# A change to a kernel

A Trainium2 kernel in raw Bass. Each change is traced through the code before it is run; then its result is given, and at the end why.

## The inputs

From the reference program:

~~~python
D_MODEL = 1024
BATCH = 1
SEQ = 1024
DEPTH = 1
HEAD_DIM = 64
N_ATTN_HEADS = 12
ATTN_WIDTH = N_ATTN_HEADS * HEAD_DIM
CONV_CHANNELS = D_MODEL // 4
MIX_WIDTH = ATTN_WIDTH + CONV_CHANNELS
IN_WIDTH = 3 * ATTN_WIDTH + 2 * CONV_CHANNELS
CONV_WIDTH = 31
DILATED_BRANCHES = ((128, 1), (512, 4), (2048, 16))
ATTN_BLOCK = 128
ROPE_THETA = 500000.0
ROPE_DIM = HEAD_DIM // 4
N_EXPERTS = 32
TOP_K = 4
D_FF = D_MODEL
SWIGLU_LIMIT = 7.0
SWIGLU_ALPHA = 1.702
MOE_BLOCK = 128
PLE_DIM = 256
NORM_EPS = 1e-6
kernel_name = "hymba_dilated_conformer_moe_ple_layer"
_drawn_inputs = setup_inputs
def setup_inputs(seed: int = 0) -> dict:
    key = jax.random.key(seed)
    ks = jax.random.split(key, 24)
    f32 = jnp.float32
    nrm = lambda k, shape, scale: jax.random.normal(k, shape, f32) * scale
    gain = lambda k, shape: 1.0 + 0.05 * jax.random.normal(k, shape, f32)
    x = jax.random.normal(ks[0], (BATCH, SEQ, D_MODEL), f32)
    p = jax.random.normal(ks[1], (DEPTH, BATCH, SEQ, PLE_DIM), f32)
    offsets = jax.random.randint(ks[2], (BATCH, 1), 0, 4096, dtype=jnp.int32)
    positions = offsets + jnp.arange(SEQ, dtype=jnp.int32)[None, :]
    return {
        "x": x,
        "p": p,
        "positions": positions,
        "g_mix_pre": gain(ks[3], (DEPTH, D_MODEL)),
        "w_in": nrm(ks[4], (DEPTH, D_MODEL, IN_WIDTH), D_MODEL ** -0.5),
        "w_dw": nrm(ks[5], (DEPTH, CONV_WIDTH, 1, CONV_CHANNELS), CONV_WIDTH ** -0.5),
        "b_dw": nrm(ks[6], (DEPTH, CONV_CHANNELS), 0.01),
        "g_conv_ln": gain(ks[7], (DEPTH, CONV_CHANNELS)),
        "b_conv_ln": nrm(ks[8], (DEPTH, CONV_CHANNELS), 0.01),
        "w_out": nrm(ks[9], (DEPTH, MIX_WIDTH, D_MODEL), MIX_WIDTH ** -0.5),
        "g_mix_post": gain(ks[10], (DEPTH, D_MODEL)),
        "g_ffn_pre": gain(ks[11], (DEPTH, D_MODEL)),
        "w_router": nrm(ks[12], (DEPTH, D_MODEL, N_EXPERTS), D_MODEL ** -0.5),
        "b_router": nrm(ks[13], (DEPTH, N_EXPERTS), 0.01),
        "w_gate_up": nrm(ks[14], (DEPTH, N_EXPERTS, D_MODEL, 2 * D_FF), D_MODEL ** -0.5),
        "b_gate_up": nrm(ks[15], (DEPTH, N_EXPERTS, 2 * D_FF), 0.01),
        "w_down": nrm(ks[16], (DEPTH, N_EXPERTS, D_FF, D_MODEL), D_FF ** -0.5),
        "b_down": nrm(ks[17], (DEPTH, N_EXPERTS, D_MODEL), 0.01),
        "g_ffn_post": gain(ks[18], (DEPTH, D_MODEL)),
        "w_ple": nrm(ks[19], (DEPTH, PLE_DIM, D_MODEL), PLE_DIM ** -0.5),
        "w_ple_gate": nrm(ks[20], (DEPTH, D_MODEL, D_MODEL), D_MODEL ** -0.5),
        "g_ple_post": gain(ks[21], (DEPTH, D_MODEL)),
    }
def setup_inputs(seed=0):
    import zlib
    import numpy as np
    out = dict(_drawn_inputs(seed))
    spreads = {}
    factors = {'b_gate_up': 8.0, 'b_down': 8.0}
    for name, (base, spread) in spreads.items():
        noise = np.random.default_rng([zlib.crc32(name.encode()), seed]).standard_normal(out[name].shape)
        drawn = base * np.exp(spread * noise) if base else spread * noise
        out[name] = __import__('jax').numpy.asarray(drawn.astype(out[name].dtype))
    for name, factor in factors.items():
        out[name] = (out[name] * factor).astype(out[name].dtype)
    return out
~~~

## The kernel

This version passes the check below. Parts that the changes do not touch are left out, as marked.

~~~python
from contextlib import ExitStack
import concourse.bass as bass
from concourse import mybir
P = 128
F32 = mybir.dt.float32
F32R = mybir.dt.float32r
I32 = mybir.dt.int32
U32 = mybir.dt.uint32
ALU = mybir.AluOpType
ACT = mybir.ActivationFunctionType
T = 1024
D = 1024
NT = T // P
KD = D // P
# ... lines 15 to 19 left out
TAPS = 31
TAPS_PER_PAIR = (TAPS - 1) // PAIRS
E = 32
TOPK = 4
DFF = 1024
PLE = 256
EPS = 1e-6
# ... lines 27 to 29 left out
TAIL = 32
GROUPS = P // TAIL
MAX_ITEMS = E + T * TOPK // (P + TAIL + 1)
MAX_BLOCKS = E + T * TOPK // P
# ... lines 34 to 44 left out
class Count:
    def __init__(self, start=0):
        self.start, self.n = start, 0
    def up(self, k=1):
        self.n += k
        return self.start + self.n
# ... lines 51 to 58 left out
def layer(nc, x, p_in, positions, g_mix_pre, w_in, w_dw, b_dw, g_conv_ln, b_conv_ln, w_out, g_mix_post,
# ... lines 60 to 62 left out
    with outer:
        stack = [outer]
        def sb(name, shape, dt=F32):
            return stack[-1].enter_context(nc.sbuf_tensor(name, shape, dt))
        def sem(name):
            return outer.enter_context(nc.semaphore(name))
        bank = outer.enter_context(nc.psum_tensor("bank", [P, 8, 512], F32))
        def banks(b, n=1):
            return bank[:, b:b + n, :].rearrange("p b c -> p (b c)")
        h1_dram = nc.dram_tensor("h1_scratch", (T, D), F32, kind="Internal").ap()
        u2_dram = nc.dram_tensor("u2_scratch", (T, D), F32, kind="Internal").ap()
        list_dram = nc.dram_tensor("token_list", (E * T + P, 1), I32, kind="Internal").ap()
        y_dram = nc.dram_tensor("expert_rows", (MAX_BLOCKS * P + P, D), F32, kind="Internal").ap()
# ... lines 76 to 78 left out
        ident = cst[:, 0:128]
# ... lines 80 to 84 left out
        ones = sb("ones", [P, P])
        row_of = sb("row_of", [P, NT, TOPK], I32)
        gate = sb("gate", [P, NT, TOPK])
        small = sb("small", [P, P * 8])
# ... lines 89 to 94 stand in the diff
        xall = sb("xall", [P, NT, D])
        mixT = xall
        uT = sb("uT", [P, KD, T])
# ... lines 98 to 100 left out
        wq = sb("wq", [P, KD, P])
        wk = sb("wk", [P, KD, P])
        qraw = sb("qraw", [P, T])
        rotc = sb("rotc", [P, T])
        qsw = sb("qsw", [P, T])
        qT = [sb(f"qT{i}", [P, T]) for i in range(2)]
        kT = [sb(f"kT{i}", [P, T]) for i in range(2)]
        S = [sb(f"S{i}", [P, T]) for i in range(4)]
        PT = sb("PT", [P, 2, 2, 512])
        mlog = sb("mlog", [P, T])
# ... lines 111 to 117 stand in the diff
        cvec = small[:, 400:406].rearrange("p (k c) -> p k c", k=3)
        wconv = raw[:, 0:2].rearrange("p a b c -> p (a b c)").rearrange("p (k n) -> p k n", k=KD)
        V = raw[:, 0:3].rearrange("p a b c -> p (a b c)").rearrange("p (t n) -> p t n", t=NT)
        wv = xall[:, 0:PAIRS].rearrange("p a b -> p (a b)").rearrange("p (k n) -> p k n", k=KD)
        bias_all = raw[:, 3:6].rearrange("p a b c -> p (a b c)")[0:E, 0:3 * D]
        bias_top = raw[:, 3:6].rearrange("p a b c -> p (a b c)")[0:E, 3 * D:6 * D]
# ... lines 124 to 176 left out
        ysb = sb("ysb", [P, D])
# ... lines 178 to 186 left out
        xt = sb("xt", [P, KD, TAIL])
        htail = sb("htail", [P, KD, TAIL])
# ... lines 189 to 192 left out
        gat_t = sb("gat_t", [P, 256])
        upc_t = sb("upc_t", [P, 256])
# ... lines 195 to 200 stand in the diff
        outer.enter_context(fin)
# ... lines 202 to 226 stand in the diff
        wc_in = sem("wc_in")
        tables_in = sem("tables_in")
# ... lines 229 to 235 stand in the diff
        xn_even = sem("xn_even")
# ... lines 237 to 243 stand in the diff
        conv_step = sem("conv_step")
        angle_step = sem("angle_step")
        trig_ready = sem("trig_ready")
# ... lines 247 to 253 stand in the diff
        qk_ready = sem("qk_ready")
        v_done = sem("v_done")
# ... lines 256 to 307 left out
        y_out = sem("y_out")
# ... lines 309 to 332 left out
        ytail_out = sem("ytail_out")
# ... lines 334 to 336 left out
        bias_out = sem("bias_out")
        bias_zero = sem("bias_zero")
# ... lines 339 to 358 stand in the diff
                    YROW: (MAX_BLOCKS - 1) * P}
        def read(eng, n, what):
            return eng.value_load(tab[0:1, bass.ds(n * 8 + what, 1)], min_val=0, max_val=ITEM_MAX[what])
        def hold(eng, s, value):
            eng.wait_ge(s, value)
            eng.sem_inc(tick, 1)
        A3 = 5
        N3 = 7
        R3 = 23
        M_AT, RANK_AT = 10, 14
# ... lines 369 to 375 stand in the diff
        def part(i):
            return 1 if i < 4 else 2
# ... lines 378 to 445 left out
        def gate_bank(q):
            return banks(2 + q % 2)
# ... lines 448 to 463 stand in the diff
            def turn_rows(n):
                pe.wait_ge(xg_in, 16 * n + 16)
                pe.wait_ge(xlo_ready, n)
                for k in range(KD):
                    mm = pe.transpose(banks(XT, 2)[:, k * P:k * P + P], xg[:, k * P:k * P + P], ident)
                mm.then_inc(xt4_done, 1)
            def turn_tail_rows(n, k1):
                hold(pe, xlo_ready, n)
# ... lines 472 to 566 left out
            def body(n, k1, tail):
                nk1 = k1 + tail
                for c in range(PIECES):
# ... lines 570 to 586 left out
                    if c == 7:
                        if tail:
                            hold(pe, ht_ready, 4 * k1 + 4)
                        with pe.If(nxt2 > 0):
                            hold(pe, xt_ready, nk1 + 1)
# ... lines 592 to 596 left out
            items.run(body)
# ... lines 598 to 663 stand in the diff
            dve.tensor_reduce(sel[:], ident.rearrange("p (j m) -> p m j", j=GROUPS), mybir.AxisListType.X,
# ... lines 665 to 713 left out
            def tail_rows(k1):
                dve.wait_ge(tail_free, PIECES * k1 + PIECES)
                dve.wait_ge(bias_d_in, 64 * k1 + 64)
                dve.wait_ge(ytail_out, 64 * k1)
# ... lines 718 to 765 left out
            items.run(body)
# ... lines 767 to 835 stand in the diff
            for t in range(NT):
# ... lines 837 to 842 left out
                    "(k p) n -> p k n", p=P)).then_inc(wk_in, 16)
# ... lines 844 to 850 stand in the diff
            load_q(0)
# ... lines 852 to 886 left out
            sp.dma_start(list_dram[0:E * T].rearrange("(p n) o -> p (n o)", p=P), zero_i).then_inc(list_zero, 16)
            for c in range(3, RAW):
                expert_piece(sp, 0, c, c)
            for t in range(NT):
# ... lines 891 to 896 left out
                sp.dma_start(h1_dram[t * P:t * P + P, :], h1[s][:]).then_inc(h1_out[s], 16)
# ... lines 898 to 910 left out
            def bias_rows(e, k):
                lo, hi = (0, 2 * DFF) if k == 0 else (2 * DFF, 3 * DFF)
                sp.dma_start(bsp[0:2, lo:hi].bitcast(F32),
                             bias_dram[bass.ds(e, 1), :, lo:hi].rearrange("e t n -> (e t) n")).then_inc(bias_in[k], 16)
# ... lines 915 to 946 left out
            all_pieces = sp.snap(read(sp, P - 1, BEFORE) * PIECES, min_val=0, max_val=MAX_ITEMS * PIECES)
# ... lines 948 to 983 stand in the diff
                pool.dma_start(cvec[:, k], col(v[0], 2), allow_slow_non_contiguous=True).then_inc(taps_in, 16)
# ... lines 985 to 988 left out
            for g in range(PAIRS):
                for m in range(2):
                    pool.wait_ge(raw_ready, group(g, 2 * m + 1) + 1)
                    pool.wait_ge(qk_ready, 2 * g + m)
                    pool.tensor_tensor(rotc[:], qraw[:], cosT[:], ALU.mult).then_inc(cos_part, 1)
            pool.wait_ge(qk_ready, 2 * PAIRS)
            pool.memset(zero_i, 0).then_inc(zero_set, 1)
            pool.wait_ge(list_zero, 16)
            with pool.Fori(0, NT) as t:
                hold(pool, pick3, R3 * t + R3)
                for k in range(TOPK):
                    pool.indirect_dma_start(out=list_dram, out_offset=bass.IndirectOffsetOnAxis(
                        ap=row_i[:, k:k + 1], axis=0), in_=tid_i[:], in_offset=None).then_inc(ids_out, 16)
            pool.wait_ge(ids_out, 16 * TOPK * NT)
# ... lines 1003 to 1009 left out
            def prepare(n):
                row = read(pool, n, ROW)
                pool.wait_ge(xt4_done, n)
                pool.dma_start(ids[:], list_dram[bass.ds(row, P), :]).then_inc(ids_in, 16)
                hold(pool, ids_in, 16 * n + 16)
                pool.indirect_dma_start(out=xg[:], out_offset=None, in_=u2_dram,
                                        in_offset=bass.IndirectOffsetOnAxis(ap=ids[:], axis=0)).then_inc(xg_in, 16)
                with pool.If(read(pool, n, TWO) > 0):
# ... lines 1018 to 1020 left out
                    pool.dma_start(ids_t[0:TAIL], list_dram[bass.ds(row + P, TAIL), :]).then_inc(ids_t_in, 16)
                    hold(pool, ids_t_in, 16 * k + 16)
                    pool.indirect_dma_start(out=xgt[0:TAIL], out_offset=None, in_=u2_dram,
                                            in_offset=bass.IndirectOffsetOnAxis(ap=ids_t[0:TAIL], axis=0)
# ... lines 1025 to 1029 left out
                    for j in range(GROUPS):
                        pool.dma_start(bias_d[j * TAIL:j * TAIL + TAIL],
                                       b_down[0, bass.ds(e, 1), j * 256:j * 256 + 256].rearrange("e n -> (e n)")
                                       .partition_broadcast(TAIL)).then_inc(bias_d_in, 16)
            prepare(0)
            with pool.Fori(0, 2) as o:
                with pool.If(read(pool, o * GROUP, LIVE) > 0):
# ... lines 1037 to 1045 stand in the diff
            pe.wait_ge(cst_in, 16)
            for t in range(NT):
# ... lines 1048 to 1050 left out
                for k in range(KD):
                    mm = pe.transpose(banks(2 * (t % 4), 2)[:, k * P:k * P + P], S[t % 4][:, k * P:k * P + P], ident)
# ... lines 1053 to 1087 left out
            def scores(s, c):
# ... lines 1089 to 1091 left out
                if i == 0 and c == 0:
                    pe.wait_ge(qk_ready, 2 * g + 2)
# ... lines 1094 to 1263 left out
            pe.matmul(banks(0)[:, 0:E], ones[:], Macc[:], start=True, stop=True).then_inc(cnt_done, 1)
            pe.wait_ge(e3, TWO_STEP)
            pe.matmul(banks(1)[:, 0:1], tri, item[:, TWO:TWO + 1], start=True, stop=True).then_inc(n2_done, 1)
            pe.transpose(banks(7)[:, 0:P], ident, ident).then_inc(stage3_end, 1)
# ... lines 1268 to 1272 left out
        def _(act):
            def square_x(t):
# ... lines 1275 to 1277 left out
                act.activation(PT[:, t % 2].rearrange("p h n -> p (h n)"), xall[:, t], ACT.Square,
                               accum_out=stat[:, t:t + 1]).then_inc(x_stat, 1)
            def scale_x(t):
                act.wait_ge(x_var, 2 * t + 2)
                act.activation(stat[:, 8 + t:9 + t], stat[:, 16 + t:17 + t], ACT.Sqrt).then_inc(x_rstd, 1)
                if t % 2 == 0:
# ... lines 1284 to 1286 left out
                    act.activation(S[t % 4][:], xall[:, t], ACT.Copy, scale=stat[:, 8 + t:9 + t]).then_inc(xn_even, 1)
# ... lines 1288 to 1292 left out
            for c in range(2):
                act.wait_ge(cproj_done, c + 1)
                act.activation(PT[:, c].rearrange("p h n -> p (h n)"), banks(4 * c + 2, 2), ACT.Sigmoid).then_inc(sig_ready, 1)
# ... lines 1296 to 1298 left out
            def qk_raw(pair, j, bank_no):
                act.wait_ge(proj_done, group(pair, j) + 1)
                act.wait_ge(qk_ready, 2 * pair + j // 2)
# ... lines 1302 to 1306 left out
            for t in range(NT):
                act.wait_ge(v_done, t + 1)
                act.activation(V[:, t], banks(4 + 2 * (t % 2), 2)[:, 0:AW], ACT.Copy).then_inc(v_ready, 1)
                if t == 3:
                    act.wait_ge(bias_raw_in, 48)
                    act.activation(bias_top.bitcast(F32R), bias_all, ACT.Copy).then_inc(bias_hi, 1)
            def exp(s):
                n = (s % NT + 1) * P
                for h in range(2):
                    b = 2 * (s % 2) + h
                    act.wait_ge(negmax, 2 * s + h + 1)
                    act.activation(S[b][:, 0:n], S[b][:, 0:n], ACT.Exp, bias=stat[:, 32 + b:33 + b],
                                   accum_out=stat[:, 36 + b:37 + b]).then_inc(exp_done, 1)
            def probs(s):
                i = s % NT
                n = width(i, 0)
                for h in range(2):
                    act.wait_ge(pt_done, 2 * chunk(s, 0) + h + 1)
                    act.activation(PT[:, 0, h, 0:n], banks(4 + h)[:, 0:n], ACT.Copy).then_inc(pt_act, 1)
            def mix(s):
                g, i = s // NT, s % NT
                act.wait_ge(pv_done, s + 1)
# ... lines 1329 to 1335 stand in the diff
            for s in range(LASTP):
                if s > 0:
# ... lines 1338 to 1345 left out
                if s == SQUARES:
                    act.wait_ge(ln_dve, 4)
                    for c in range(2):
                        act.activation(glu[:, c, 0:T], conv[:, c], ACT.Square).then_inc(ln_act, 1)
                if s == ROOT:
                    act.wait_ge(ln_dve, 7)
                    act.activation(glu[:, 1, 0:T], glu[:, 0, 0:T], ACT.Sqrt).then_inc(ln_act, 1)
                if s == GATES:
                    for c in range(2):
                        act.wait_ge(ln_dve, 9 + 2 * c)
                        act.activation(glu[:, c, 0:T], conv[:, c], ACT.Sigmoid).then_inc(ln_act, 1)
            def rows_in(t):
# ... lines 1358 to 1361 left out
                act.activation(h1[t % 2][:], banks(2, 2), ACT.Copy).then_inc(a3, 1)
                act.wait_ge(a3, A3 * t + 1)
                act.activation(junk3[:], h1[t % 2][:], ACT.Square, accum_out=st3[:, t % 2, 0:1]).then_inc(a3, 1)
            def root_mix(t):
                act.wait_ge(norm3, N3 * t + 2)
                act.activation(st3[:, t % 2, 2:3], st3[:, t % 2, 1:2], ACT.Sqrt).then_inc(a3, 1)
            def square_h(t):
                act.wait_ge(a3, A3 * t + 3)
                act.wait_ge(norm3, N3 * t + 4)
                act.activation(junk3[:], h1[t % 2][:], ACT.Square, accum_out=st3[:, t % 2, 3:4]).then_inc(a3, 1)
            def root_h(t):
                act.wait_ge(norm3, N3 * t + 6)
                act.activation(st3[:, t % 2, 5:6], st3[:, t % 2, 4:5], ACT.Sqrt).then_inc(a3, 1)
            def columns_u2(t, half):
                act.wait_ge(u2t_done, 2 * t + half + 1)
                act.activation(u2T[:, 4 * half:4 * half + 4].rearrange("p k n -> p (k n)"),
                               banks(4 + half if t == NT - 1 else 7), ACT.Copy).then_inc(u2t_ready, 1)
# ... lines 1379 to 1424 left out
            def hidden(n, j):
                act.wait_ge(ht_done, 4 * n + j + 1)
                act.activation(hhi[:, 2 * j:2 * j + 2].rearrange("p k n -> p (k n)"), banks(HT)[:, 0:256],
                               ACT.Copy).then_inc(hhi_ready, 1)
            def tail_sigmoid(k1, j):
                act.wait_ge(gat_t_ready, 4 * k1 + j + 1)
                act.activation(sig_t[0:TAIL], gat_t[0:TAIL], ACT.Sigmoid, scale=ALPHA).then_inc(sig_t_done, 1)
            def tail_hidden(k1, j):
                act.wait_ge(htt_done, 4 * k1 + j + 1)
                act.activation(htail[:, 2 * j:2 * j + 2].rearrange("p k n -> p (k n)"), banks(XT)[:, 0:2 * TAIL],
                               ACT.Copy).then_inc(ht_ready, 1)
            def rows_out(n, row):
                act.wait_ge(y_out, 16 * n)
                for d in range(2):
                    act.wait_ge(y_done, n + 1) if d == 0 else act.wait_ge(w_free, PIECES * n + PIECES)
                    act.activation(ysb[:, d * 512:d * 512 + 512], banks(d), ACT.Copy).then_inc(y_used[d], 1)
                act.wait_ge(y_used[1], n + 1)
                act.dma_start(y_dram[bass.ds(row, P), :], ysb[:]).then_inc(y_out, 16)
            def tail_rows_out(k1, row):
                act.wait_ge(ytail_ready, k1 + 1)
                for j in range(GROUPS):
                    act.dma_start(y_dram[bass.ds(row + P, TAIL), j * 256:j * 256 + 256],
                                  ysb_t[j * TAIL:j * TAIL + TAIL]).then_inc(ytail_out, 16)
# ... lines 1448 to 1456 left out
            def body(n, k1, tail):
                nk1 = k1 + tail
                for c in range(PIECES):
# ... lines 1460 to 1489 left out
                        tail_rows_out(k1, row)
                    if c == 11:
# ... lines 1492 to 1500 stand in the diff
            dve.wait_ge(cst_in, 16)
            dve.wait_ge(vec_in, 32)
            def stat_x(t):
                dve.wait_ge(x_stat, t + 1)
                dve.tensor_scalar(stat[:, 24 + t:25 + t], stat[:, t:t + 1], 1.0 / D, EPS, ALU.mult, ALU.add).then_inc(x_var, 1)
                dve.wait_ge(x_var, 2 * t + 1)
                dve.reciprocal(stat[:, 16 + t:17 + t], stat[:, 24 + t:25 + t]).then_inc(x_var, 1)
# ... lines 1508 to 1512 left out
            def columns_x(t):
                dve.wait_ge(xt_done, t + 1)
                dve.tensor_tensor(uT[:, :, t * P:t * P + P],
                                  banks(2 * (t % 4), 2).rearrange("p (k n) -> p k n", k=KD),
                                  gpre.unsqueeze(2).to_broadcast([P, KD, P]), ALU.mult).then_inc(ut_ready, 1)
# ... lines 1518 to 1527 left out
            dve.tensor_copy(posf[:], qT[0][:].bitcast(I32)).then_inc(angle_step, 1)
            dve.wait_ge(angle_step, a.up())
            dve.tensor_scalar(ang[:], posf[:], freq, None, ALU.mult).then_inc(angle_step, 1)
            dve.wait_ge(angle_step, a.up())
            for turn, dst in ((0.0, rs), (0.25, rc)):
                dve.tensor_scalar(kk[:], ang[:], 1.0 / TWO_PI, turn, ALU.mult, ALU.add).then_inc(angle_step, 1)
                dve.wait_ge(angle_step, a.up())
                dve.tensor_scalar(kk[:], kk[:], ROUND, ROUND, ALU.add, ALU.subtract).then_inc(angle_step, 1)
                dve.wait_ge(angle_step, a.up())
                dve.scalar_tensor_tensor(out=dst[:], in0=kk[:], scalar=-C1, in1=ang[:], op0=ALU.mult,
                                         op1=ALU.add).then_inc(angle_step, 1)
                dve.wait_ge(angle_step, a.up())
                dve.scalar_tensor_tensor(out=dst[:], in0=kk[:], scalar=-C2, in1=dst[:], op0=ALU.mult,
                                         op1=ALU.add).then_inc(angle_step, 1)
                dve.wait_ge(angle_step, a.up())
                dve.scalar_tensor_tensor(out=dst[:], in0=kk[:], scalar=-C3, in1=dst[:], op0=ALU.mult,
                                         op1=ALU.add).then_inc(angle_step, 1)
                dve.wait_ge(angle_step, a.up())
                dve.tensor_scalar(dst[:], dst[:], turn * TWO_PI, PI_IN, ALU.add, ALU.min).then_inc(angle_step, 1)
                dve.wait_ge(angle_step, a.up())
# ... lines 1548 to 1554 stand in the diff
                dve.tensor_tensor(glu[:, c, TAPS - 1:], banks(4 * c, 2), PT[:, c].rearrange("p h n -> p (h n)"),
                                  ALU.mult).then_inc(glu_ready, 1)
            for c in range(2):
                dve.wait_ge(glu_ready, c + 1)
                dve.tensor_scalar(conv[:, c], glu[:, c, TAPS - 1:], wdw[:, c, TAPS - 1:TAPS], cvec[:, 0, c:c + 1],
                                  ALU.mult, ALU.add).then_inc(conv_step, 1)
            def tap(j):
                for c in range(2):
                    dve.wait_ge(conv_step, 2 * j + c + 1)
                    dve.scalar_tensor_tensor(out=conv[:, c], in0=glu[:, c, j:j + T], scalar=wdw[:, c, j:j + 1],
                                             in1=conv[:, c], op0=ALU.mult, op1=ALU.add).then_inc(conv_step, 1)
            def rotate(g, m):
                dst = (qT, kT)[m][g % 2]
                dve.wait_ge(swap_in, 64 * (2 * g + m + 1))
                dve.tensor_tensor(dst[:], qsw[:], sinT[:], ALU.mult).then_inc(rot_step, 1)
                dve.wait_ge(rot_step, 2 * g + m + 1)
                dve.wait_ge(cos_part, 2 * g + m + 1)
                dve.tensor_tensor(dst[:], dst[:], rotc[:], ALU.add).then_inc(qk_ready, 1)
# ... lines 1573 to 1586 left out
            def mask(s, c):
# ... lines 1588 to 1592 left out
                for h in range(2):
# ... lines 1594 to 1600 left out
                    dve.tensor_tensor_reduce(out=S[b][:, c * 512:c * 512 + w], in0=score_bank(s, c, h)[:, 0:w],
                                             in1=mlog[:, T - n + c * 512:T - n + c * 512 + w], scale=1.0, scalar=NEG,
                                             op0=ALU.add, op1=ALU.max, accum_out=mx).then_inc(mask_done, 1)
# ... lines 1604 to 1676 left out
            def mix_var(t):
                st = st3[:, t % 2]
# ... lines 1679 to 1692 left out
            def h_var(t):
                st = st3[:, t % 2]
# ... lines 1695 to 1857 left out
    half = _ROPE_DIM // 2
# ... lines 1859 to 1890 left out
~~~

## The check

Each version is built for the chip and then run in the instruction-level simulator with its race detector on. The run must end, and the outputs must be finite and agree with the reference within bounds. A version can fail by a data race, a semaphore race, a deadlock, NaN or inf, wrong values, a read of memory that it has not written, or a refusal by the build. The simulator fills memory that was never written with NaN and refuses most reads of bytes that still belong to an earlier tile.

## Change 1, to the kernel above

~~~diff
--- before.py
+++ after.py
@@ -89,6 +89,7 @@
         tab = small[0:1, :].bitcast(I32)
         raw = sb("raw", [P, RAW, 4, 512])
         zeros = sb("zeros", [P, 256])
+        conv = sb("conv", [P, 2, T])
         pre = ExitStack()
         outer.enter_context(pre)
         stack.append(pre)
@@ -111,7 +112,6 @@
         cosT = sb("cosT", [P, T])
         sinT = sb("sinT", [P, T])
         glu = sb("glu", [P, 2, TAPS - 1 + T])
-        conv = sb("conv", [P, 2, T])
         stat = small[:, 2 * P:2 * P + 64]
         gpre = small[:, 320:320 + KD]
         wdw = small[:, 336:336 + 2 * TAPS].rearrange("p (c k) -> p c k", c=2)
@@ -195,6 +195,7 @@
         sig_t = sb("sig_t", [P, 256])
         hid_t = sb("hid_t", [P, 256])
         ysb_t = sb("ysb_t", [P, 256])
+        mark = sb("mark", [P, 1])
         stack.pop()
         moe.close()
         fin = ExitStack()
@@ -202,25 +203,26 @@
         stack.append(fin)
         wpg = raw[:, 0:4].rearrange("p a b c -> p (a b c)").rearrange("p (k n) -> p k n", k=KD)
         wpl = raw[:, 4].rearrange("p b c -> p (b c)").rearrange("p (k n) -> p k n", k=2)
+        ptile = conv[:].rearrange("p c (t n) -> p (c t) n", n=PLE)
+        pl = sb("pl", [P, NT, D])
+        h2T = [sb(f"h2T{i}", [P, KD, P]) for i in range(2)]
+        pT = [sb(f"pT{i}", [P, 2, P]) for i in range(2)]
         yg = [sb(f"yg{i}", [P, TOPK, D]) for i in range(2)]
-        rsel = sb("rsel", [P, 2, TOPK], I32)
-        h2 = [sb(f"h2_{i}", [P, D]) for i in range(2)]
-        pt = [sb(f"pt{i}", [P, PLE]) for i in range(2)]
-        h2T = sb("h2T", [P, KD, P])
-        pT = sb("pT", [P, 2, P])
+        gfp = sb("gfp", [P, D])
+        gpp = sb("gpp", [P, D])
+        h2 = [sb(f"h2_{i}", [P, D]) for i in range(4)]
         sg5 = sb("sg5", [P, D])
         ffn = sb("ffn", [P, D])
         ple = sb("ple", [P, D])
         junk5 = sb("junk5", [P, D])
-        gfp = sb("gfp", [P, D])
-        gpp = sb("gpp", [P, D])
-        st5 = sb("st5", [P, 2, 8])
+        junk6 = sb("junk6", [P, D])
+        st5 = sb("st5", [P, NT, 8])
         stack.pop()
         fin.close()
         tick = sem("tick")
         cst_in = sem("cst_in")
         vec_in = sem("vec_in")
-        zeros_set = sem("zeros_set")
+        pool_set = sem("pool_set")
         rows_zero = sem("rows_zero")
         taps_in = sem("taps_in")
         x_in = [sem(f"x_in{i}") for i in range(4)]
@@ -229,7 +231,6 @@
         wq_in = sem("wq_in")
         wk_in = sem("wk_in")
         wv_in = sem("wv_in")
-        ones_set = sem("ones_set")
         x_stat = sem("x_stat")
         x_var = sem("x_var")
         x_rstd = sem("x_rstd")
@@ -237,7 +238,6 @@
         xn_odd = sem("xn_odd")
         xt_done = sem("xt_done")
         ut_ready = sem("ut_ready")
-        glu_pad = sem("glu_pad")
         cproj_done = sem("cproj_done")
         sig_ready = sem("sig_ready")
         glu_ready = sem("glu_ready")
@@ -247,7 +247,6 @@
         sign_set = sem("sign_set")
         proj_done = sem("proj_done")
         raw_ready = sem("raw_ready")
-        swap_zero = sem("swap_zero")
         swap_in = sem("swap_in")
         cos_part = sem("cos_part")
         rot_step = sem("rot_step")
@@ -339,20 +338,24 @@
         bias_in = [sem(f"bias_in{k}") for k in range(2)]
         bias_used = [sem(f"bias_used{k}") for k in range(2)]
         stage4_end = sem("stage4_end")
-        w5_in = sem("w5_in")
+        wpg_in = sem("wpg_in")
+        p5_in = sem("p5_in")
         gain5_in = sem("gain5_in")
-        rsel_set = sem("rsel_set")
+        tp_done = sem("tp_done")
+        pt_ready = sem("pt_ready")
+        pp_done = sem("pp_done")
+        pl_ready = sem("pl_ready")
         yg_in = [sem(f"yg_in{i}") for i in range(2)]
-        h5_in = [sem(f"h5_in{i}") for i in range(2)]
+        h5_in = [sem(f"h5_in{i}") for i in range(4)]
         ffn_dve = sem("ffn_dve")
         ffn_act = sem("ffn_act")
+        sg_done = sem("sg_done")
         ple_dve = sem("ple_dve")
         ple_act = sem("ple_act")
-        ple_read = sem("ple_read")
         t5_done = sem("t5_done")
         t5_ready = sem("t5_ready")
         g5_done = sem("g5_done")
-        out_dma = [sem(f"out_dma{i}") for i in range(2)]
+        out_dma = sem("out_dma")
         block = outer.enter_context(nc.Block())
         EXPERT, ROW, TWO, NTWO, LIVE, BEFORE, START, YROW = range(8)
         ITEM_MAX = {EXPERT: E - 1, ROW: E * T - P, TWO: 1, NTWO: MAX_ITEMS, LIVE: 1, BEFORE: MAX_ITEMS,
@@ -369,7 +372,7 @@
         LASTP = (PAIRS - 1) * NT
         OUT_K = ((0, 1, 2, 3), tuple(k for k in range(4, KD) if k != PAIRS - 1))
         F5 = 8
-        L5 = 4
+        L5 = 5
         TWO_STEP = 42
         TABLE_STEP = 48
         STEPS = PAIRS * NT
@@ -448,16 +451,13 @@
         XT, SUM, HT, ACC = 4, 5, 6, 7
         AHEAD = 4
         def pool_fin(pool):
-            def fetch5(i, s):
-                t = 2 * i + s
-                hold(pool, rsel_set, t + 1)
+            for t in range(NT):
+                if t >= 2:
+                    pool.wait_ge(ffn_dve, F5 * (t - 2) + TOPK)
                 for k in range(TOPK):
-                    pool.indirect_dma_start(out=yg[s][:, k], out_offset=None, in_=y_dram,
-                                            in_offset=bass.IndirectOffsetOnAxis(ap=rsel[:, s, k:k + 1], axis=0)
-                                            ).then_inc(yg_in[s], 16)
-            with pool.Fori(0, NT // 2) as i:
-                fetch5(i, 0)
-                fetch5(i, 1)
+                    pool.indirect_dma_start(out=yg[t % 2][:, k], out_offset=None, in_=y_dram,
+                                            in_offset=bass.IndirectOffsetOnAxis(ap=row_of[:, t, k:k + 1], axis=0)
+                                            ).then_inc(yg_in[t % 2], 16)
         def experts_pe(pe):
             pe.wait_ge(bias_zero, 2)
             pe.wait_ge(sel_set, 1)
@@ -598,66 +598,117 @@
             pe.transpose(banks(HT)[:, 0:P], ident, ident).then_inc(stage4_end, 1)
             pe.wait_ge(stage4_end, 4)
         def out_pe(pe):
-            pe.wait_ge(w5_in, 32)
-            def turn5(i, s):
-                t = 2 * i + s
+            def turn_p(t):
+                if t >= 2:
+                    pe.wait_ge(pt_ready, t - 1)
+                for k in range(2):
+                    mm = pe.transpose(banks(t % 2)[:, k * P:k * P + P], ptile[:, t, k * P:k * P + P], ident)
+                mm.then_inc(tp_done, 1)
+            def p_product(t):
+                pe.wait_ge(pt_ready, t + 1)
+                if t >= 2:
+                    pe.wait_ge(pl_ready, t - 1)
+                for half in range(2):
+                    for k in range(2):
+                        mm = pe.matmul(banks(2 + 2 * (t % 2) + half), pT[t % 2][:, k], wpl[:, k, half * 512:half * 512 + 512],
+                                       start=(k == 0), stop=(k == 1))
+                mm.then_inc(pp_done, 1)
+            def turn_h(t):
                 pe.wait_ge(ffn_dve, F5 * t + F5)
+                if t == 0:
+                    pe.wait_ge(pt_ready, NT)
+                else:
+                    pe.wait_ge(t5_ready, t)
                 for k in range(KD):
-                    pe.transpose(banks(0, 2)[:, k * P:k * P + P], h2[s][:, k * P:k * P + P], ident)
-                for k in range(2):
-                    mm = pe.transpose(banks(2)[:, k * P:k * P + P], pt[s][:, k * P:k * P + P], ident)
+                    mm = pe.transpose(banks(0, 2)[:, k * P:k * P + P], h2[t % 4][:, k * P:k * P + P], ident)
                 mm.then_inc(t5_done, 1)
-                pe.wait_ge(t5_ready, 2 * t + 2)
-                pe.wait_ge(ple_read, t)
-                for half in range(2):
-                    for k in range(KD):
-                        pe.matmul(banks(4 + half), h2T[:, k], wpg[:, k, half * 512:half * 512 + 512],
-                                  start=(k == 0), stop=(k == KD - 1))
-                    for k in range(2):
-                        mm = pe.matmul(banks(6 + half), pT[:, k], wpl[:, k, half * 512:half * 512 + 512],
-                                       start=(k == 0), stop=(k == 1))
-                mm.then_inc(g5_done, 1)
-            with pe.Fori(0, NT // 2) as i:
-                turn5(i, 0)
-                turn5(i, 1)
+            def gate_half(t, half):
+                if half == 0:
+                    pe.wait_ge(t5_ready, t + 1)
+                    if t >= 2:
+                        pe.wait_ge(sg_done, t - 1)
+                    else:
+                        pe.wait_ge(pl_ready, NT)
+                for k in range(KD):
+                    mm = pe.matmul(banks(4 + 2 * (t % 2) + half), h2T[t % 2][:, k], wpg[:, k, half * 512:half * 512 + 512],
+                                   start=(k == 0), stop=(k == KD - 1))
+                return mm
+            pe.wait_ge(p5_in, 32)
+            turn_p(0)
+            for t in range(NT):
+                if t + 1 < NT:
+                    turn_p(t + 1)
+                p_product(t)
+            pe.wait_ge(wpg_in, 16)
+            turn_h(0)
+            for t in range(NT):
+                gate_half(t, 0)
+                if t + 1 < NT:
+                    turn_h(t + 1)
+                gate_half(t, 1).then_inc(g5_done, 1)
         def act_fin(act):
-            act.activation(ysb[:, 0:1], ysb[:, 1:2], ACT.Copy).then_inc(stage4_end, 1)
+            act.activation(mark[:, 0:1], ident[:, 0:1], ACT.Copy).then_inc(stage4_end, 1)
             act.wait_ge(stage4_end, 4)
-            def ffn_part(i, s):
-                t = 2 * i + s
+            def columns_p(t):
+                act.wait_ge(tp_done, t + 1)
+                if t >= 2:
+                    act.wait_ge(pp_done, t - 1)
+                act.activation(pT[t % 2][:].rearrange("p k n -> p (k n)"), banks(t % 2)[:, 0:2 * P],
+                               ACT.Copy).then_inc(pt_ready, 1)
+            def rows_p(t):
+                act.wait_ge(pp_done, t + 1)
+                act.activation(pl[:, t], banks(2 + 2 * (t % 2), 2), ACT.Copy).then_inc(pl_ready, 1)
+            def square_ffn(t):
                 act.wait_ge(ffn_act, 2 * t)
-                act.wait_ge(ffn_dve, F5 * t + 4)
-                act.activation(junk5[:], ffn[:], ACT.Square, accum_out=st5[:, s, 0:1]).then_inc(ffn_act, 1)
-                act.wait_ge(ffn_dve, F5 * t + 6)
-                act.activation(st5[:, s, 2:3], st5[:, s, 1:2], ACT.Sqrt).then_inc(ffn_act, 1)
-            def columns5(i, s):
-                act.wait_ge(t5_done, 2 * i + s + 1)
-                act.activation(h2T[:].rearrange("p k n -> p (k n)"), banks(0, 2), ACT.Copy).then_inc(t5_ready, 1)
-                act.activation(pT[:].rearrange("p k n -> p (k n)"), banks(2)[:, 0:2 * P], ACT.Copy).then_inc(t5_ready, 1)
-            def gates5(i, s):
-                t = 2 * i + s
+                act.wait_ge(ffn_dve, F5 * t + TOPK)
+                act.activation(junk5[:], ffn[:], ACT.Square, accum_out=st5[:, t, 0:1]).then_inc(ffn_act, 1)
+            def root_ffn(t):
+                act.wait_ge(ffn_dve, F5 * t + TOPK + 2)
+                act.activation(st5[:, t, 2:3], st5[:, t, 1:2], ACT.Sqrt).then_inc(ffn_act, 1)
+            def columns_h(t):
+                act.wait_ge(t5_done, t + 1)
+                if t >= 2:
+                    act.wait_ge(g5_done, t - 1)
+                act.activation(h2T[t % 2][:].rearrange("p k n -> p (k n)"), banks(0, 2), ACT.Copy).then_inc(t5_ready, 1)
+            def gates(t):
                 act.wait_ge(g5_done, t + 1)
-                act.wait_ge(ple_act, 3 * t)
-                act.activation(sg5[:], banks(4, 2), ACT.Sigmoid).then_inc(ple_act, 1)
-            def ple_part(i, s):
-                t = 2 * i + s
-                act.wait_ge(ple_read, t + 1)
-                act.activation(sg5[:], ple[:], ACT.Square, accum_out=st5[:, s, 3:4]).then_inc(ple_act, 1)
-                act.wait_ge(ple_dve, L5 * t + 2)
-                act.activation(st5[:, s, 5:6], st5[:, s, 4:5], ACT.Sqrt).then_inc(ple_act, 1)
-            def two_tiles(i, s, j, r):
-                ffn_part(j, r)
-                gates5(i, s)
-                columns5(j, r)
-                ple_part(i, s)
-            ffn_part(0, 0)
-            columns5(0, 0)
-            with act.Fori(0, NT // 2 - 1) as i:
-                two_tiles(i, 0, i, 1)
-                two_tiles(i, 1, i + 1, 0)
-            two_tiles(NT // 2 - 1, 0, NT // 2 - 1, 1)
-            gates5(NT // 2 - 1, 1)
-            ple_part(NT // 2 - 1, 1)
+                if t >= 1:
+                    act.wait_ge(ple_dve, L5 * (t - 1) + 1)
+                act.activation(sg5[:], banks(4 + 2 * (t % 2), 2), ACT.Sigmoid).then_inc(sg_done, 1)
+            def square_ple(t):
+                act.wait_ge(ple_act, 2 * t)
+                act.wait_ge(ple_dve, L5 * t + 1)
+                act.activation(junk6[:], ple[:], ACT.Square, accum_out=st5[:, t, 3:4]).then_inc(ple_act, 1)
+            def root_ple(t):
+                act.wait_ge(ple_dve, L5 * t + 3)
+                act.activation(st5[:, t, 5:6], st5[:, t, 4:5], ACT.Sqrt).then_inc(ple_act, 1)
+            columns_p(0)
+            for t in range(NT):
+                if t + 1 < NT:
+                    columns_p(t + 1)
+                rows_p(t)
+                if t == 5:
+                    square_ffn(0)
+                    root_ffn(0)
+            columns_h(0)
+            square_ffn(1)
+            root_ffn(1)
+            for t in range(NT):
+                if t >= 1:
+                    gates(t - 1)
+                if t + 2 < NT:
+                    square_ffn(t + 2)
+                if t >= 1:
+                    square_ple(t - 1)
+                if t + 1 < NT:
+                    columns_h(t + 1)
+                if t + 2 < NT:
+                    root_ffn(t + 2)
+                if t >= 1:
+                    root_ple(t - 1)
+            gates(NT - 1)
+            square_ple(NT - 1)
+            root_ple(NT - 1)
         def experts_dve(dve):
             dve.memset(one_r[:].bitcast(F32), 1.0).then_inc(bias_zero, 1)
             dve.memset(bsp[:].bitcast(F32), 0.0).then_inc(bias_zero, 1)
@@ -767,69 +818,68 @@
             dve.memset(gat[:, 0:1], 0.0).then_inc(stage4_end, 1)
             dve.wait_ge(stage4_end, 4)
         def out_dve(dve):
-            def pick(i, s):
-                t = 2 * i + s
-                dve.tensor_copy(rsel[:, s], row_of[:, bass.ds(t, 1)].rearrange("p t k -> p (t k)")).then_inc(rsel_set, 1)
-            def ffn_part(i, s, following=True):
-                t = 2 * i + s
+            def combine(t):
                 n = Count(F5 * t)
                 dve.wait_ge(ffn_dve, n.up(0))
-                dve.wait_ge(yg_in[s], 16 * TOPK * (i + 1))
-                gt = gate[:, bass.ds(t, 1)].rearrange("p t k -> p (t k)")
-                dve.tensor_scalar(ffn[:], yg[s][:, 0], gt[:, 0:1], None, ALU.mult).then_inc(ffn_dve, 1)
-                dve.wait_ge(ffn_dve, n.up())
+                dve.wait_ge(yg_in[t % 2], 16 * TOPK * (t // 2 + 1))
+                dve.tensor_scalar(ffn[:], yg[t % 2][:, 0], gate[:, t, 0:1], None, ALU.mult).then_inc(ffn_dve, 1)
                 for k in range(1, TOPK):
-                    dve.scalar_tensor_tensor(out=ffn[:], in0=yg[s][:, k], scalar=gt[:, k:k + 1], in1=ffn[:],
+                    dve.wait_ge(ffn_dve, n.up())
+                    dve.scalar_tensor_tensor(out=ffn[:], in0=yg[t % 2][:, k], scalar=gate[:, t, k:k + 1], in1=ffn[:],
                                              op0=ALU.mult, op1=ALU.add).then_inc(ffn_dve, 1)
-                    dve.wait_ge(ffn_dve, n.up())
-                if following:
-                    pick(i + 1, s)
+            def ffn_var(t):
+                st = st5[:, t]
                 dve.wait_ge(ffn_act, 2 * t + 1)
-                dve.tensor_scalar(st5[:, s, 1:2], st5[:, s, 0:1], 1.0 / D, EPS, ALU.mult, ALU.add).then_inc(ffn_dve, 1)
-                dve.wait_ge(ffn_dve, n.up())
-                dve.reciprocal(st5[:, s, 1:2], st5[:, s, 1:2]).then_inc(ffn_dve, 1)
-                n.up()
+                dve.tensor_scalar(st[:, 1:2], st[:, 0:1], 1.0 / D, EPS, ALU.mult, ALU.add).then_inc(ffn_dve, 1)
+                dve.wait_ge(ffn_dve, F5 * t + TOPK + 1)
+                dve.reciprocal(st[:, 1:2], st[:, 1:2]).then_inc(ffn_dve, 1)
+            def ffn_norm(t):
+                if t == 0:
+                    dve.wait_ge(gain5_in, 32)
                 dve.wait_ge(ffn_act, 2 * t + 2)
-                dve.scalar_tensor_tensor(out=ffn[:], in0=ffn[:], scalar=st5[:, s, 2:3], in1=gfp[:],
+                dve.scalar_tensor_tensor(out=ffn[:], in0=ffn[:], scalar=st5[:, t, 2:3], in1=gfp[:],
                                          op0=ALU.mult, op1=ALU.mult).then_inc(ffn_dve, 1)
-                dve.wait_ge(ffn_dve, n.up())
-                dve.wait_ge(h5_in[s], 32 * i + 32)
-                dve.tensor_tensor(h2[s][:], h2[s][:], ffn[:], ALU.add).then_inc(ffn_dve, 1)
-                n.up()
-                assert n.n == F5, n.n
-            def ple_part(i, s):
-                t = 2 * i + s
-                n = Count(L5 * t)
-                dve.wait_ge(ple_act, 3 * t + 1)
-                dve.wait_ge(ple_dve, n.up(0))
-                dve.tensor_tensor(ple[:], banks(6, 2), sg5[:], ALU.mult).then_inc(ple_read, 1)
-                dve.wait_ge(ple_act, 3 * t + 2)
-                dve.tensor_scalar(st5[:, s, 4:5], st5[:, s, 3:4], 1.0 / D, EPS, ALU.mult, ALU.add).then_inc(ple_dve, 1)
-                dve.wait_ge(ple_dve, n.up())
-                dve.reciprocal(st5[:, s, 4:5], st5[:, s, 4:5]).then_inc(ple_dve, 1)
-                n.up()
-                dve.wait_ge(ple_act, 3 * t + 3)
-                dve.scalar_tensor_tensor(out=ple[:], in0=ple[:], scalar=st5[:, s, 5:6], in1=gpp[:],
+                dve.wait_ge(ffn_dve, F5 * t + TOPK + 3)
+                dve.wait_ge(h5_in[t % 4], 16 * (t // 4 + 1))
+                dve.tensor_tensor(h2[t % 4][:], h2[t % 4][:], ffn[:], ALU.add).then_inc(ffn_dve, 1)
+            def gated_ple(t):
+                dve.wait_ge(sg_done, t + 1)
+                dve.wait_ge(ple_dve, L5 * t)
+                if t == 0:
+                    dve.wait_ge(pl_ready, NT)
+                dve.tensor_tensor(ple[:], pl[:, t], sg5[:], ALU.mult).then_inc(ple_dve, 1)
+            def ple_var(t):
+                st = st5[:, t]
+                dve.wait_ge(ple_act, 2 * t + 1)
+                dve.tensor_scalar(st[:, 4:5], st[:, 3:4], 1.0 / D, EPS, ALU.mult, ALU.add).then_inc(ple_dve, 1)
+                dve.wait_ge(ple_dve, L5 * t + 2)
+                dve.reciprocal(st[:, 4:5], st[:, 4:5]).then_inc(ple_dve, 1)
+            def ple_norm(t):
+                dve.wait_ge(ple_act, 2 * t + 2)
+                dve.scalar_tensor_tensor(out=ple[:], in0=ple[:], scalar=st5[:, t, 5:6], in1=gpp[:],
                                          op0=ALU.mult, op1=ALU.mult).then_inc(ple_dve, 1)
-                dve.wait_ge(ple_dve, n.up())
-                dve.tensor_tensor(h2[s][:], h2[s][:], ple[:], ALU.add).then_inc(ple_dve, 1)
-                n.up()
-                assert n.n == L5, n.n
-            pick(0, 0)
-            pick(0, 1)
-            dve.wait_ge(gain5_in, 32)
-            ffn_part(0, 0)
-            def pair5(i, following=True):
-                ffn_part(i, 1)
-                ple_part(i, 0)
-                ffn_part(i + 1, 0, following)
-                ple_part(i, 1)
-            with dve.Fori(0, NT // 2 - 2) as i:
-                pair5(i)
-            pair5(NT // 2 - 2, False)
-            ffn_part(NT // 2 - 1, 1, False)
-            ple_part(NT // 2 - 1, 0)
-            ple_part(NT // 2 - 1, 1)
+                dve.wait_ge(ple_dve, L5 * t + 4)
+                dve.tensor_tensor(h2[t % 4][:], h2[t % 4][:], ple[:], ALU.add).then_inc(ple_dve, 1)
+            for t in range(2):
+                combine(t)
+                ffn_var(t)
+                ffn_norm(t)
+            for t in range(NT):
+                if t + 2 < NT:
+                    combine(t + 2)
+                if t >= 1:
+                    gated_ple(t - 1)
+                if t + 2 < NT:
+                    ffn_var(t + 2)
+                if t >= 1:
+                    ple_var(t - 1)
+                if t + 2 < NT:
+                    ffn_norm(t + 2)
+                if t >= 1:
+                    ple_norm(t - 1)
+            gated_ple(NT - 1)
+            ple_var(NT - 1)
+            ple_norm(NT - 1)
         @block.sync
         def _(sp):
             sp.dma_start(cst[:], consts).then_inc(cst_in, 16)
@@ -844,7 +894,7 @@
             def swap(g, m):
                 half = HD // 8
                 sp.wait_ge(raw_ready, group(g, 2 * m + 1) + 1)
-                sp.wait_ge(qk_ready, 2 * g + m) if g or m else sp.wait_ge(swap_zero, 1)
+                sp.wait_ge(qk_ready, 2 * g + m) if g or m else sp.wait_ge(pool_set, 4)
                 for r in (0, HD):
                     sp.dma_start(qsw[r:r + half], qraw[r + half:r + 2 * half]).then_inc(swap_in, 16)
                     sp.dma_start(qsw[r + half:r + 2 * half], qraw[r:r + half]).then_inc(swap_in, 16)
@@ -948,36 +998,30 @@
             all_tails = sp.snap(read(sp, P - 1, NTWO) * PIECES, min_val=0, max_val=MAX_ITEMS * PIECES)
             hold(sp, lo_ready, all_pieces)
             hold(sp, tail_free, all_tails)
-            sp.dma_start(wpg[:], w_ple_gate[0].rearrange("(k p) n -> p k n", p=P)).then_inc(w5_in, 16)
-            sp.dma_start(wpl[:], w_ple[0].rearrange("(k p) n -> p k n", p=P)).then_inc(w5_in, 16)
+            sp.dma_start(ptile, p_in[0, 0].rearrange("(t p) n -> p t n", p=P)).then_inc(p5_in, 16)
+            sp.dma_start(wpl, w_ple[0].rearrange("(k p) n -> p k n", p=P)).then_inc(p5_in, 16)
+            sp.dma_start(wpg, w_ple_gate[0].rearrange("(k p) n -> p k n", p=P)).then_inc(wpg_in, 16)
             sp.wait_ge(stage4_end, 4)
             sp.dma_start(gfp[:], g_ffn_post[0].partition_broadcast(P)).then_inc(gain5_in, 16)
+            def load5(t):
+                sp.dma_start(h2[t % 4][:], h1_dram[t * P:t * P + P, :]).then_inc(h5_in[t % 4], 16)
+            load5(0)
             sp.dma_start(gpp[:], g_ple_post[0].partition_broadcast(P)).then_inc(gain5_in, 16)
-            def load5(i, s):
-                t = 2 * i + s
-                sp.dma_start(h2[s][:], h1_dram[bass.ds(t * P, P), :]).then_inc(h5_in[s], 16)
-                sp.dma_start(pt[s][:], p_in[0, 0, bass.ds(t * P, P), :]).then_inc(h5_in[s], 16)
-            def store5(i, s):
-                t = 2 * i + s
+            for t in range(1, 4):
+                load5(t)
+            for t in range(NT):
                 sp.wait_ge(ple_dve, L5 * t + L5)
-                sp.dma_start(out[0, bass.ds(t * P, P), :], h2[s][:]).then_inc(out_dma[s], 16)
-            load5(0, 0)
-            load5(0, 1)
-            with sp.Fori(0, NT // 2 - 1) as i:
-                for s in range(2):
-                    store5(i, s)
-                    sp.wait_ge(out_dma[s], 16 * i + 16)
-                    load5(i + 1, s)
-            for s in range(2):
-                store5(NT // 2 - 1, s)
-            for s in range(2):
-                sp.wait_ge(out_dma[s], 16 * NT // 2)
+                sp.dma_start(out[0, t * P:t * P + P, :], h2[t % 4][:]).then_inc(out_dma, 16)
+                if t + 4 < NT:
+                    sp.wait_ge(out_dma, 16 * (t + 1))
+                    load5(t + 4)
+            sp.wait_ge(out_dma, 16 * NT)
         @block.gpsimd
         def _(pool):
-            pool.memset(zeros[:], 0.0).then_inc(zeros_set, 1)
-            pool.memset(ones[:], 1.0).then_inc(ones_set, 1)
-            pool.memset(glu[:, :, 0:TAPS - 1], 0.0).then_inc(glu_pad, 1)
-            pool.memset(qsw[:], 0.0).then_inc(swap_zero, 1)
+            pool.memset(zeros[:], 0.0).then_inc(pool_set, 1)
+            pool.memset(ones[:], 1.0).then_inc(pool_set, 1)
+            pool.memset(glu[:, :, 0:TAPS - 1], 0.0).then_inc(pool_set, 1)
+            pool.memset(qsw[:], 0.0).then_inc(pool_set, 1)
             pool.dma_start(gpre, col(g_mix_pre[0], KD), allow_slow_non_contiguous=True).then_inc(vec_in, 16)
             pool.dma_start(qT[0][:].bitcast(I32), positions[0].partition_broadcast(P)).then_inc(vec_in, 16)
             for k, v in enumerate((b_dw, g_conv_ln, b_conv_ln)):
@@ -1037,9 +1081,12 @@
                     with pool.Fori(o * GROUP, o * GROUP + GROUP) as n:
                         with pool.If(read(pool, n + 1, LIVE) > 0):
                             prepare(n + 1)
-            pool.wait_ge(stage4_end, 3)
+            stored = pool.snap(read(pool, P - 1, BEFORE) * 16, min_val=0, max_val=MAX_ITEMS * 16)
+            stored_t = pool.snap(read(pool, P - 1, NTWO) * 64, min_val=0, max_val=MAX_ITEMS * 64)
             pool.memset(ids[:], 0).then_inc(stage4_end, 1)
             pool.wait_ge(stage4_end, 4)
+            hold(pool, y_out, stored)
+            hold(pool, ytail_out, stored_t)
             pool_fin(pool)
         @block.tensor
         def _(pe):
@@ -1329,7 +1376,7 @@
                 act.activation(mixT[:, g, i * P:i * P + P], banks(6)[:, 0:P], ACT.Copy).then_inc(mix_ready, 1)
             exp(0)
             qk_raw(1, 0, 7)
-            act.wait_ge(zeros_set, 1)
+            act.wait_ge(pool_set, 1)
             reps = (MAX_BLOCKS + 1) * D // 256
             act.dma_start(y_dram.rearrange("(p r) (c n) -> p (r c) n", p=P, n=256),
                           zeros[:].unsqueeze(1).to_broadcast([P, reps, 256])).then_inc(rows_zero, 16)
@@ -1492,9 +1539,6 @@
                         with act.If(nxt2 > 0):
                             tail_sigmoid(nk1, 0)
             items.run(body)
-            stored = read(act, P - 1, BEFORE) * 16, read(act, P - 1, NTWO) * 64
-            act.wait_ge(y_out, stored[0])
-            act.wait_ge(ytail_out, stored[1])
             act_fin(act)
         @block.vector
         def _(dve):
@@ -1548,7 +1592,7 @@
             dve.tensor_scalar(rs[:], rs[:], -PI_IN, None, ALU.max).then_inc(angle_step, 1)
             dve.tensor_scalar(rc[:], rc[:], -PI_IN, None, ALU.max).then_inc(angle_step, 1)
             dve.tensor_reduce(stat[:, 56:57], rotm, mybir.AxisListType.X, ALU.add).then_inc(sign_set, 1)
-            dve.wait_ge(glu_pad, 1)
+            dve.wait_ge(pool_set, 3)
             dve.wait_ge(taps_in, 80)
             for c in range(2):
                 dve.wait_ge(sig_ready, c + 1)
~~~

### Trace

1. Hunks in order.
   - `conv` leaves the `pre` stack and becomes persistent.
   - `mark` [P,1] is added at the end of the expert stack.
   - The final-stage buffers are reordered and enlarged: `pl`, two `h2T`, two `pT`, four `h2`, `junk6`, `st5` [P,8,8]. `ptile` is a view of `conv`.
   - `zeros_set`, `ones_set`, `glu_pad` and `swap_zero` merge into `pool_set`.
   - New stage-5 semaphores appear, and `out_dma` becomes a single one. `L5` goes from 4 to 5.
   - `pool_fin`, `out_pe`, `act_fin` and `out_dve` are rewritten as unrolled loops.
   - SP loads `ptile`, `wpl` and `wpg` before `stage4_end`. Its loads and stores of `h2` use four slots.
   - Pool drops `pool.wait_ge(stage4_end, 3)` and takes over the `y_out` and `ytail_out` waits from ACT.

2. `pool_set`. Pool issues the memsets of `zeros`, `ones`, `glu` padding and `qsw`, so the values are 1, 2, 3, 4. ACT waits 1 for `zeros`, DVE waits 3 for `glu`, SP waits 4 for `qsw`. All increments come from one engine, and the Trainium skill's PSUM page says the GpSimdE queue is strict FIFO. Each threshold names its own memset or a later one. No printed wait used `ones_set`, so its removal takes no wait away.

3. `ptile`. `conv` [P,2,1024] becomes [P,8,256] by `p c (t n) -> p (c t) n`. The source is `(t p) n -> p t n`, also [128,8,256]. Its DMA follows `hold(sp, lo_ready, all_pieces)`, long after the layer-norm readers of `conv`. The bytes belong to no expert tile. PE waits `p5_in` 32, which is the full total of the two DMAs (`ptile`, `wpl`). `wpg` has its own semaphore, waited at 16.

4. PSUM in the PLE product.
   - `turn_p(t)` writes bank t%2. At t=2 it waits `pt_ready` 1, so `columns_p(0)` has read bank 0.
   - `p_product(0)` writes banks 2 and 3, `p_product(1)` banks 4 and 5, `p_product(2)` banks 2 and 3 after `pl_ready` 1. At t=7 it waits 6, that is `rows_p(5)`.
   - `columns_p(2)` reuses `pT[0]` after `pp_done` 1.
   - No bank has two owners at once.

5. PSUM in the gate product.
   - `turn_h(0)` uses banks 0 and 1 after `pt_ready` 8. `turn_h(t)` waits `t5_ready` t, so `columns_h(t-1)` has read them.
   - `gate_half(0)` uses banks 4 and 5 and `gate_half(1)` banks 6 and 7, both after `pl_ready` 8. At t=2 the wait is `sg_done` 1, so `gates(0)` has read banks 4 and 5.
   - `columns_h(t)` waits `g5_done` t-1 before rewriting `h2T[t%2]`. Closed.

6. DVE counts for `ffn_dve`. Combine gives 4, variance 2, norm 2, total 8 = F5. Tile 0: combine to 4, `tensor_scalar` 5, reciprocal 6, scale 7, add 8. ACT's root waits 8t+6 and the add waits 8t+7. Tile 7 runs from 56 to 64. `combine(t)` waits 8t, and `ffn_var(t-1)` had already waited for ACT's square of the old `ffn`.

7. `ple_dve`. Gated product 1, var 2, reciprocal 3, scale 4, add 5 = L5. `root_ple` waits 5t+3, `ple_norm`'s add waits 5t+4, the store waits 5t+5. `gates(t)` waits 5(t-1)+1 before rewriting `sg5`. `ple_act` gives 2 per tile, and 2t+1 and 2t+2 match. Is the `h2` add of `ffn_norm(7)` seen complete by DVE before `ple_norm(7)`? PE waits `ffn_dve` 64, then `g5_done` 8, `sg_done` 8, then DVE: ordered.

8. Gathers. Pool loads `yg[0]` for t=2 after `ffn_dve` 4, the last read in `combine(0)`. `yg_in[0]` reaches 64, then 128, and the waits are 64*(t//2+1). `row_of` is read directly, one [P,1] column per DMA; its stage-3 writer is ordered by `stage4_end`, and nothing printed in stage 5 writes it.

9. Stores. For t=0..3 each store is followed by `out_dma` 16(t+1) with only stores 0..t issued, so all of them must have landed. Stores 4..7 share the final wait for 128, the full sum. `load5(4)` gives `h5_in[0]` 32, matching `ffn_norm(4)`.

10. Cycle check. ACT's `square_ffn(0)` at t=5 needs `combine(0)`, which needs only Pool's gather. `columns_h(0)` needs `turn_h(0)`, which needs `ffn_dve` 8, which needs `root_ffn(0)`: already issued. At t=0, `columns_h(1)` needs `ffn_dve` 16 and hence `root_ffn(1)`, already issued. At t=2, `ffn_norm(4)` needs store 0, hence `ple_norm(0)`, done at t=1. At t=6, `columns_h(7)` needs `ffn_norm(7)`, done at t=5. There is no cycle.

11. The ACT waits removed. `stored` covered both the `y_dram` writes and the reads of `ysb` and `ysb_t`. The DRAM half moves to Pool: `hold(pool, y_out, stored)` and the `ytail_out` hold stand before the gathers. The SBUF half now guards what Pool starts, `yg`, and what waits for those gathers, such as `ffn`. `pl`, `gfp` and `h2` may be written once `stage4_end` is 4, with the last `ysb` DMA still reading. Do their bytes overlap `ysb`? In `fin`, `pl` covers the first 32 KiB, `h2T` and `pT` reach 42 KiB, `yg` 74 KiB, and the rest about 118 KiB. The offsets of `ysb` and `ysb_t` depend on lines left out. ACT's stage mark moved from `ysb` to `mark`, and `yg` now sits behind `pT`, which suits an overlap with `yg` alone. The printed lines do not settle it.

12. The Pool wait removed. `pool.memset(ids[:], 0)` now follows the last `prepare` without a wait for its `xg_in`. The gather takes its offsets from `ids`. The Trainium skill's DMA page says SWDGE descriptors are computed on the GpSimd cores, so the offsets are consumed by the Pool instruction that stands in front of the memset on the same queue. The destination `xg` is not touched by the memset. If the detector charges the offset read to the DMA until completion, this is a race. The printed lines favour Pool's own order, without proving it.

13. Space. The final stage is about 118 KiB plus `raw` and the small persistent tensors. The pre stage keeps its total, since `conv` only moves. The expert stage grows by 8 KiB and 4 bytes; its total cannot be formed.

14. Weighing. The semaphore arithmetic, banks and slot reuse of the new pipeline all close. Two places stay open: the pending `ysb` read under early final-stage writes, and the `ids` memset. Neither is a certain failure. The riskiest new access is the `y_dram` gather, closed by `hold(pool, y_out, stored)` and its tail twin. The forecast is a pass with moderate confidence; a data race is the main alternative.

Verdict before the run: it passes the check (chance of passing: 62 in 100).

### Result

The version passed the check. It also gave the right result on a Trainium2 chip.

## Why change 1 passed

A near version failed with a data race:

~~~text
RaceCondition: Single-core race (core 0)
WRITE(ysb) without proper synchronization with prior op READ(ysb) that updates y_out to 608, but this WRITE only waited on y_out >= 592. The prior op is SDMA packets on HWDGE queue of Activation (qActDynamicHW) engines 0,1,2,3,4,5,6,7,8,9,10,11,12,13,14,15 (#70 on engine 0).
[cut]
~~~

From that version to this one:

~~~diff
--- before.py
+++ after.py
@@ -196,4 +196,5 @@
         hid_t = sb("hid_t", [P, 256])
         ysb_t = sb("ysb_t", [P, 256])
+        mark = sb("mark", [P, 1])
         stack.pop()
         moe.close()
@@ -647,5 +648,5 @@
                 gate_half(t, 1).then_inc(g5_done, 1)
         def act_fin(act):
-            act.activation(ysb[:, 0:1], ysb[:, 1:2], ACT.Copy).then_inc(stage4_end, 1)
+            act.activation(mark[:, 0:1], ident[:, 0:1], ACT.Copy).then_inc(stage4_end, 1)
             act.wait_ge(stage4_end, 4)
             def columns_p(t):
~~~

The removed ACT lines `act.wait_ge(y_out, stored[0])` and `act.wait_ge(ytail_out, stored[1])` protected two things: the rows in `y_dram`, and the SBUF source of the last expert stores. The first moved to Pool, where `hold(pool, y_out, stored)` and its tail twin precede every gather from `y_dram`.

The most breakable place is ACT's own stage marker. `rows_out` waits `y_out` 16n before refilling `ysb`, then issues a DMA that reads `ysb`. With n = 37 the last wait is 592, and that item's DMA raises `y_out` to 608. The near version then ran `act.activation(ysb[:, 0:1], ...)` with no further wait, and its message names exactly that: a WRITE(ysb) against a READ(ysb) that updates `y_out` to 608, with only 592 waited on. In the older kernel the removed wait for the full total stood before this write.

The passing version writes `mark[:, 0:1]` and reads `ident`, so the marker does not touch `ysb`. The rule comes from the message, and the Trainium skill agrees: only the full semaphore increment shows that a DMA is done. Final-stage tiles over `ysb` also have to be safe. `yg` sits behind Pool's holds, but the offset of `ysb` is not printed; the detector reported no race there.

The trace in hindsight. The forecast was right. Step 11 decided it: it saw that the removed waits also covered reads of `ysb`, and that "ACT's stage mark moved from `ysb` to `mark`". It did not say that the old marker would itself race, and step 14 named the `y_dram` gather as the riskiest access instead. 

Step 11's overlap doubt rested on left-out lines and step 12's on a guess about when the gather consumes `ids`. The simulator pass settles both for the checker only on these inputs and the paths they executed: no race was reported on final-stage writes or on the `ids` memset. The chip run gave right values, which does not prove either ordering.

To carry over. When a wait on a store's completion moves to another engine, list every later write to the store's SBUF source, on any engine and through any tile over its bytes, one-column marker writes on the old engine included, and check what each still waits on.
